# Rescheduling of the attention phase's bias, key and query loads and sample key transposes, and of the gate evacuations in the RWKV phase

A Trainium2 kernel in raw Bass, reviewed for correctness before it was run.

## The reference

~~~python
import math
import jax
import jax.numpy as jnp
from jax import lax
import numpy as np
D_MODEL = 1024
BATCH = 1
SEQ = 1024
DEPTH = 1
DEC_BATCH = 8
DEC_SEQ = 8
PAST_LEN = 2048
PAGE_SIZE = 128
HEAD_DIM = 64
A_WIDTH = D_MODEL // 2
N_HEADS_A = A_WIDTH // HEAD_DIM
IDX_HEADS = 4
IDX_DIM = 64
IDX_SCALE = (IDX_HEADS * IDX_DIM) ** -0.5
ATT_SCALE = HEAD_DIM ** -0.5
TOPK_MAX = 256
Q_BLOCK = 128
REL_BUCKETS = 32
REL_MAX_DIST = 128
HEAD_B = 64
B_WIDTH = D_MODEL // 2
N_HEADS_B = B_WIDTH // HEAD_B
D_DECAY = 64
D_AAA = 64
D_GATE = 128
GN_EPS = 64e-5
D_FF = 4 * D_MODEL
RMS_EPS = 1e-6
RWKV_SPLIT = (B_WIDTH, D_DECAY, B_WIDTH, B_WIDTH, D_AAA, D_GATE)
RWKV_COLS = 3 * B_WIDTH + D_DECAY + D_AAA + D_GATE
RWKV_OFF = 3 * A_WIDTH + IDX_HEADS * IDX_DIM + IDX_DIM + IDX_HEADS
SPLIT_SIZES = (A_WIDTH, A_WIDTH, A_WIDTH, IDX_HEADS * IDX_DIM, IDX_DIM, IDX_HEADS, RWKV_COLS, D_MODEL, D_MODEL)
N_COLS = RWKV_OFF + RWKV_COLS + 2 * D_MODEL
kernel_name = 'hybrid_dsa_rwkv7_gated_step'
def _rmsnorm(x, g):
    xf = x.astype(jnp.float32)
    y = xf * lax.rsqrt(jnp.mean(xf * xf, axis=-1, keepdims=True) + RMS_EPS)
    return (y * g.astype(jnp.float32)).astype(x.dtype)
def _split(x, sizes):
    out, off = [], 0
    for s in sizes:
        out.append(x[..., off:off + s])
        off += s
    return out
def _rel_bucket(dist):
    max_exact = REL_BUCKETS // 2
    d_f = jnp.maximum(dist, max_exact).astype(jnp.float32)
    large = max_exact + (jnp.log(d_f / max_exact) / math.log(REL_MAX_DIST / max_exact)
                         * (REL_BUCKETS - max_exact)).astype(jnp.int32)
    large = jnp.minimum(large, REL_BUCKETS - 1)
    return jnp.where(dist < max_exact, dist, large)
def _indexer_scores(q_idx, w_idx, k_idx):
    dots = jnp.einsum('bthd,bsd->bths', q_idx, k_idx).astype(jnp.float32)
    w = w_idx.astype(jnp.float32) * IDX_SCALE
    return jnp.einsum('bths,bth->bts', jax.nn.relu(dots), w)
def _sparse_attention(q, k_sel, v_sel, dist, rel_bias):
    valid = dist >= 0
    bias = rel_bias.astype(jnp.float32)[_rel_bucket(jnp.maximum(dist, 0))]
    logits = jnp.einsum('bthd,btkhd->bthk', q, k_sel).astype(jnp.float32) * ATT_SCALE
    logits = logits + jnp.moveaxis(bias, -1, -2)
    logits = jnp.where(valid[:, :, None, :], logits, -jnp.inf)
    probs = jax.nn.softmax(logits, axis=-1)
    return jnp.einsum('bthk,btkhd->bthd', probs.astype(v_sel.dtype), v_sel)
def _gather_rows(rows, idx):
    return jax.vmap(lambda r, i: r[i])(rows, idx)
def _prompt_attention(q, k, v, q_idx, w_idx, k_idx, rel_bias):
    b, s = q.shape[0], q.shape[1]
    topk = min(TOPK_MAX, s // 4)
    key_pos = jnp.arange(s)
    def block(i):
        t0 = i * Q_BLOCK
        qb = lax.dynamic_slice_in_dim(q, t0, Q_BLOCK, axis=1)
        qib = lax.dynamic_slice_in_dim(q_idx, t0, Q_BLOCK, axis=1)
        wib = lax.dynamic_slice_in_dim(w_idx, t0, Q_BLOCK, axis=1)
        q_pos = t0 + jnp.arange(Q_BLOCK)
        scores = _indexer_scores(qib, wib, k_idx)
        causal = key_pos[None, :] <= q_pos[:, None]
        scores = jnp.where(causal[None], scores, -jnp.inf)
        _, sel = lax.top_k(scores, topk)
        dist = q_pos[None, :, None] - sel
        return _sparse_attention(qb, _gather_rows(k, sel), _gather_rows(v, sel), dist, rel_bias)
    out = lax.map(block, jnp.arange(s // Q_BLOCK))
    return jnp.moveaxis(out, 0, 1).reshape(b, s, N_HEADS_A, HEAD_DIM)
def _sample_attention(q, k, v, q_idx, w_idx, k_idx, cache_k, cache_v, cache_idx_k, page_table, rel_bias):
    b, t = q.shape[0], q.shape[1]
    n_pages = page_table.shape[1]
    past = n_pages * PAGE_SIZE
    n_keys = past + t
    topk = min(TOPK_MAX, n_keys // 4)
    past_idx_k = cache_idx_k[page_table].reshape(b, past, IDX_DIM)
    all_idx_k = jnp.concatenate([past_idx_k, k_idx.astype(past_idx_k.dtype)], axis=1)
    scores = _indexer_scores(q_idx, w_idx, all_idx_k)
    q_pos = past + jnp.arange(t)
    causal = jnp.arange(n_keys)[None, :] <= q_pos[:, None]
    scores = jnp.where(causal[None], scores, -jnp.inf)
    _, sel = lax.top_k(scores, topk)
    from_past = (sel < past)[..., None, None]
    past_sel = jnp.minimum(sel, past - 1)
    phys = jax.vmap(lambda pt, i: pt[i])(page_table, past_sel // PAGE_SIZE)
    slot = past_sel % PAGE_SIZE
    new_sel = jnp.clip(sel - past, 0, t - 1)
    k_sel = jnp.where(from_past, cache_k[phys, slot], _gather_rows(k, new_sel).astype(cache_k.dtype))
    v_sel = jnp.where(from_past, cache_v[phys, slot], _gather_rows(v, new_sel).astype(cache_v.dtype))
    dist = q_pos[None, :, None] - sel
    return _sparse_attention(q, k_sel, v_sel, dist, rel_bias)
def _rwkv_branch(cur, prev, wkv0, p):
    b, t = cur.shape[0], cur.shape[1]
    mixed = cur + (prev - cur) * p['rwkv_mu']
    r, wd, k, v, ad, gd = _split(mixed, RWKV_SPLIT)
    w_log = -jax.nn.softplus(-(p['rwkv_w0'] + jnp.tanh(wd) @ p['rwkv_w2'])) - 0.5
    decay = jnp.exp(-jnp.exp(w_log.astype(jnp.float32)))
    a = jax.nn.sigmoid(p['rwkv_a0'] + ad @ p['rwkv_a2'])
    g = jax.nn.sigmoid(gd) @ p['rwkv_g2']
    def heads(z):
        return z.astype(jnp.float32).reshape(b, t, N_HEADS_B, HEAD_B)
    kk = heads(k * p['rwkv_k_k'])
    kk = kk / jnp.maximum(jnp.linalg.norm(kk, axis=-1, keepdims=True), 1e-12)
    k = k * (1 + (a - 1) * p['rwkv_k_a'])
    rh, wh, kh, vh, ah = heads(r), heads(decay), heads(k), heads(v), heads(a)
    def step(state, inp):
        r_t, w_t, k_t, v_t, a_t, b_t = inp
        sa = jnp.einsum('bhvk,bhk->bhv', state, a_t)
        state = (state * w_t[:, :, None, :] + sa[..., None] * b_t[:, :, None, :]
                 + v_t[..., None] * k_t[:, :, None, :])
        return state, jnp.einsum('bhvk,bhk->bhv', state, r_t)
    xs = tuple(jnp.moveaxis(z, 1, 0) for z in (rh, wh, kh, vh, -kk, kk * ah))
    state, ys = lax.scan(step, wkv0.astype(jnp.float32), xs)
    y = jnp.moveaxis(ys, 0, 1)
    mean = jnp.mean(y, axis=-1, keepdims=True)
    var = jnp.mean(jnp.square(y - mean), axis=-1, keepdims=True)
    yn = ((y - mean) * lax.rsqrt(var + GN_EPS)).reshape(b, t, B_WIDTH)
    yn = yn * p['rwkv_ln_w'].astype(jnp.float32) + p['rwkv_ln_b'].astype(jnp.float32)
    bonus = jnp.sum(rh * kh * p['rwkv_r_k'].astype(jnp.float32), axis=-1, keepdims=True) * vh
    out = (yn + bonus.reshape(b, t, B_WIDTH)) * g.astype(jnp.float32)
    return out.astype(cur.dtype), state
def _layer(x, shift_row, wkv0, attend, p):
    b, t = x.shape[0], x.shape[1]
    h = _rmsnorm(x, p['norm_mix'])
    proj = h @ p['w_in']
    q, k, v, q_idx, k_idx, w_idx, rw, gate_a, gate_b = _split(proj, SPLIT_SIZES)
    q = q.reshape(b, t, N_HEADS_A, HEAD_DIM)
    k = k.reshape(b, t, N_HEADS_A, HEAD_DIM)
    v = v.reshape(b, t, N_HEADS_A, HEAD_DIM)
    q_idx = q_idx.reshape(b, t, IDX_HEADS, IDX_DIM)
    att = attend(q, k, v, q_idx, w_idx, k_idx).reshape(b, t, A_WIDTH)
    prev_row = shift_row @ p['w_in'][:, RWKV_OFF:RWKV_OFF + RWKV_COLS]
    rw_prev = jnp.concatenate([prev_row[:, None, :], rw[:, :-1]], axis=1)
    rwkv_y, wkv_new = _rwkv_branch(rw, rw_prev, wkv0, p)
    merged = (jax.nn.sigmoid(gate_a) * (att @ p['w_branch_a'])
              + jax.nn.sigmoid(gate_b) * (rwkv_y @ p['w_branch_b']))
    x = x + merged @ p['w_out']
    hm = _rmsnorm(x, p['norm_mlp'])
    x = x + jnp.square(jax.nn.relu(hm @ p['w_mlp_in'])) @ p['w_mlp_out']
    return x, k, v, k_idx, wkv_new, h[:, -1]
def setup_inputs(seed: int = 0) -> dict:
    key = jax.random.key(seed)
    ks = jax.random.split(key, 32)
    n_pages = PAST_LEN // PAGE_SIZE
    n_used = DEC_BATCH * n_pages
    n_pool = n_used + max(1, n_used // 4)
    def nrm(k, shape, scale):
        return jax.random.normal(k, shape, jnp.float32) * scale
    inp = {}
    inp['x_prompt'] = nrm(ks[0], (BATCH, SEQ, D_MODEL), 1.0)
    inp['x_sample'] = nrm(ks[1], (DEC_BATCH, DEC_SEQ, D_MODEL), 1.0)
    inp['cache_k'] = nrm(ks[2], (n_pool, PAGE_SIZE, N_HEADS_A, HEAD_DIM), 1.0)
    inp['cache_v'] = nrm(ks[3], (n_pool, PAGE_SIZE, N_HEADS_A, HEAD_DIM), 1.0)
    inp['cache_idx_k'] = nrm(ks[4], (n_pool, PAGE_SIZE, IDX_DIM), 1.0)
    inp['state_wkv'] = nrm(ks[5], (DEC_BATCH, N_HEADS_B, HEAD_B, HEAD_B), 0.3)
    inp['state_shift'] = nrm(ks[6], (DEC_BATCH, D_MODEL), 1.0)
    inp['page_table'] = jax.random.permutation(ks[7], n_pool)[:n_used].reshape(DEC_BATCH, n_pages).astype(jnp.int32)
    inp['rel_bias'] = nrm(ks[8], (REL_BUCKETS, N_HEADS_A), 0.5)
    inp['norm_mix'] = 1.0 + nrm(ks[9], (D_MODEL,), 0.05)
    inp['w_in'] = nrm(ks[10], (D_MODEL, N_COLS), D_MODEL ** -0.5)
    inp['rwkv_mu'] = jax.random.uniform(ks[11], (RWKV_COLS,), jnp.float32)
    inp['rwkv_w0'] = jax.random.uniform(ks[12], (B_WIDTH,), jnp.float32, -6.0, -1.0)
    inp['rwkv_w2'] = nrm(ks[13], (D_DECAY, B_WIDTH), 0.1 * D_DECAY ** -0.5)
    inp['rwkv_a0'] = nrm(ks[14], (B_WIDTH,), 0.3)
    inp['rwkv_a2'] = nrm(ks[15], (D_AAA, B_WIDTH), D_AAA ** -0.5)
    inp['rwkv_g2'] = nrm(ks[16], (D_GATE, B_WIDTH), D_GATE ** -0.5)
    inp['rwkv_k_k'] = 0.85 + nrm(ks[17], (B_WIDTH,), 0.05)
    inp['rwkv_k_a'] = 1.0 + nrm(ks[18], (B_WIDTH,), 0.05)
    inp['rwkv_r_k'] = nrm(ks[19], (N_HEADS_B, HEAD_B), 0.1)
    inp['rwkv_ln_w'] = 1.0 + nrm(ks[20], (B_WIDTH,), 0.05)
    inp['rwkv_ln_b'] = nrm(ks[21], (B_WIDTH,), 0.02)
    inp['w_branch_a'] = nrm(ks[22], (A_WIDTH, D_MODEL), A_WIDTH ** -0.5)
    inp['w_branch_b'] = nrm(ks[23], (B_WIDTH, D_MODEL), B_WIDTH ** -0.5)
    inp['w_out'] = nrm(ks[24], (D_MODEL, D_MODEL), D_MODEL ** -0.5)
    inp['norm_mlp'] = 1.0 + nrm(ks[25], (D_MODEL,), 0.05)
    inp['w_mlp_in'] = nrm(ks[26], (D_MODEL, D_FF), D_MODEL ** -0.5)
    inp['w_mlp_out'] = nrm(ks[27], (D_FF, D_MODEL), D_FF ** -0.5)
    inp['norm_final'] = 1.0 + nrm(ks[28], (D_MODEL,), 0.05)
    return inp
def reference(x_prompt, x_sample, cache_k, cache_v, cache_idx_k, state_wkv, state_shift, page_table,
              rel_bias, norm_mix, w_in, rwkv_mu, rwkv_w0, rwkv_w2, rwkv_a0, rwkv_a2, rwkv_g2,
              rwkv_k_k, rwkv_k_a, rwkv_r_k, rwkv_ln_w, rwkv_ln_b, w_branch_a, w_branch_b, w_out,
              norm_mlp, w_mlp_in, w_mlp_out, norm_final):
    p = dict(norm_mix=norm_mix, w_in=w_in, rwkv_mu=rwkv_mu, rwkv_w0=rwkv_w0, rwkv_w2=rwkv_w2,
             rwkv_a0=rwkv_a0, rwkv_a2=rwkv_a2, rwkv_g2=rwkv_g2, rwkv_k_k=rwkv_k_k, rwkv_k_a=rwkv_k_a,
             rwkv_r_k=rwkv_r_k, rwkv_ln_w=rwkv_ln_w, rwkv_ln_b=rwkv_ln_b, w_branch_a=w_branch_a,
             w_branch_b=w_branch_b, w_out=w_out, norm_mlp=norm_mlp, w_mlp_in=w_mlp_in,
             w_mlp_out=w_mlp_out)
    def prompt_attend(q, k, v, q_idx, w_idx, k_idx):
        return _prompt_attention(q, k, v, q_idx, w_idx, k_idx, rel_bias)
    def sample_attend(q, k, v, q_idx, w_idx, k_idx):
        return _sample_attention(q, k, v, q_idx, w_idx, k_idx, cache_k, cache_v, cache_idx_k,
                                 page_table, rel_bias)
    b_p = x_prompt.shape[0]
    zero_shift = jnp.zeros((b_p, D_MODEL), x_prompt.dtype)
    zero_wkv = jnp.zeros((b_p, N_HEADS_B, HEAD_B, HEAD_B), jnp.float32)
    h_p, k_prompt, v_prompt, idxk_prompt, wkv_prompt, shift_prompt = _layer(
        x_prompt, zero_shift, zero_wkv, prompt_attend, p)
    h_s, k_sample, v_sample, idxk_sample, wkv_sample, shift_sample = _layer(
        x_sample, state_shift, state_wkv, sample_attend, p)
    y_prompt = _rmsnorm(h_p, norm_final)
    y_sample = _rmsnorm(h_s, norm_final)
    return (y_prompt, y_sample, k_prompt, v_prompt, idxk_prompt, wkv_prompt, shift_prompt,
            k_sample, v_sample, idxk_sample, wkv_sample, shift_sample)
_drawn_inputs = setup_inputs
def setup_inputs(seed=0):
    import zlib
    import numpy as np
    out = dict(_drawn_inputs(seed))
    spreads = {}
    factors = {'rwkv_w2': 8.0, 'rwkv_ln_w': 3.822, 'rwkv_ln_b': 8.0, 'rel_bias': 3.198}
    for name, (base, spread) in spreads.items():
        noise = np.random.default_rng([zlib.crc32(name.encode()), seed]).standard_normal(out[name].shape)
        drawn = base * np.exp(spread * noise) if base else spread * noise
        out[name] = jnp.asarray(drawn.astype(out[name].dtype))
    for name, factor in factors.items():
        out[name] = (out[name] * factor).astype(out[name].dtype)
    return out
~~~

## The kernel before

This version passed the check below.

Parts that the change does not touch are left out, as marked.

~~~python
import itertools
from contextlib import ExitStack
import concourse.bass as bass
import numpy as np
from concourse import mybir
F32 = mybir.dt.float32
BF16 = mybir.dt.bfloat16
I32 = mybir.dt.int32
ALU = mybir.AluOpType
ACT = mybir.ActivationFunctionType
AX = mybir.AxisListType
ds = bass.ds
D = 1024
KO = D // 128
TP = 1024
NB, ST = 8, 8
TS = NB * ST
NT = TP + TS
NTX = NT + NB
PAST, PAGE = 2048, 128
NPG = PAST // PAGE
HA, DH = 8, 64
HP = HA // 2
IH = 4
TOPK = 256
FF = 4 * D
NEG = -1.0e30
W_Q, W_K, W_V, W_QI, W_KI, W_WI = 0, 512, 1024, 1536, 1792, 1856
W_RW = 1860
W_R, W_WD, W_RK, W_RV, W_AD, W_GD = (W_RW + o for o in (0, 512, 576, 1088, 1600, 1664))
W_GA, W_GB = 3652, 4676
B_QI, B_KI, B_R, B_RK, B_RV, B_LO, B_GD, B_Q, B_K, B_V, NBLK = 0, 2, 3, 7, 11, 15, 16, 17, 21, 25, 29
CH = [(0, 384), (384, 384), (768, 320)]
CHX = [(0, 384), (384, 384), (768, 328)]
class Prog:
# ... lines 36 to 44 left out
    def sb(self, name, shape, dt=F32, stack=None):
        return (stack or self.stack).enter_context(self.nc.sbuf_tensor(self._name(name), shape, dt))
    def ps(self, name, shape, stack):
        return stack.enter_context(self.nc.psum_tensor(self._name(name), shape, F32))
    def sem(self, name):
        self.sems.append(self.counts.enter_context(self.nc.semaphore(self._name(name))))
# ... lines 51 to 68 left out
    def dram(self, name, shape, dt=F32):
        return self.nc.dram_tensor(name, shape, dt, kind="Internal").ap()
# ... lines 71 to 115 left out
NI = TP // 128
SEARCHED = [i for i in range(NI) if (i + 1) * 128 > TOPK]
S_OFF = {i: sum((j + 1) * 128 for j in SEARCHED if j < i) for i in SEARCHED}
S_ALL = sum((i + 1) * 128 for i in SEARCHED)
M_OFF = [sum((j + 1) * 128 for j in range(i)) for i in range(NI + 1)]
NKS = PAST + TS
def load_and_norm(nc, p, x_prompt, x_sample, state_shift, gain, w_in):
    own = ExitStack()
    RING = 4
# ... lines 125 to 136 left out
    N, W = NI + 1, [128] * NI + [TS]
    with own, nc.Block() as block:
# ... lines 139 to 221 left out
        def _(dve):
            V = nc.vector
# ... lines 224 to 245 left out
W_SLOTS = 4
# ... lines 247 to 252 left out
DIRECT, ROUNDS = 9, 30
# ... lines 254 to 264 left out
def project_score_select(nc, p, w_in, rel_bias, one_hot, idxk_prompt, idxk_sample, cache_idx_k, page_table, shift_prompt,
# ... lines 266 to 269 left out
    SLOTS, RING = W_SLOTS, 4
# ... lines 271 to 299 left out
    B = p.ps("first_banks", [128, 8, 512], own)
# ... lines 301 to 306 left out
    S = {n: p.sem("ps_" + n) for n in names}
# ... lines 308 to 315 left out
    NU = len(units)
    tiles = [(j, 128, p.sc[:, S_OFF[i]:S_OFF[i] + (i + 1) * 128]) for j, i in enumerate(SEARCHED)]
    tiles.append((nj - 1, TS, p.ss[0:TS, :]))
    BY_ACT = [g for g in range(NPG) if g % 3 == 2]
    BY_SP = [g for g in range(NPG) if g % 3 != 2]
    CHUNK, NEW, ITEM, PASTS, BATCH = 4.9, 46.0, 0.5, 68.0, 1.3
    PAIRS, STEP, SELECT, ROUND, FINISH = 3 * CHUNK * NBK + 0.3, 1.84, 94.0, 8.0, 7.0
    STEPS, BY_ACT2, BY_DVE2 = ("P1", "P5", "P6", "P2", "P7", "P3", "P4"), ("P1", "P5", "P6", "P4"), ("P2", "P7", "P3")
    FIRST = {"P2": "P1", "P7": "P5", "P3": "P6"}
# ... lines 325 to 347 left out
    with own, nc.Block() as block:
# ... lines 349 to 459 left out
        def _(pool):
            p.clear_last(pool)
            G = nc.gpsimd
# ... lines 463 to 465 left out
            for n, x in enumerate((low, gd)):
                pool.wait_ge(S["kept"], 3 * (4 + n))
                xs, ds_ = (t[:, TP:NT].rearrange("p (b t) -> p b t", b=NB) for t in (x, dif))
                ch.mark(G.tensor_tensor(dif[:, 1:TP], x[:, 0:TP - 1], x[:, 1:TP], ALU.subtract))
# ... lines 470 to 472 left out
                ch.done(G.tensor_scalar(dif[:, :], dif[:, :], mul[:, n:n + 1], None, ALU.mult))
                G.tensor_tensor(x[:, 0:NT], x[:, 0:NT], dif[:, :], ALU.add).then_inc(S["mixed"], 1)
                pool.wait_ge(S["mixed"], n + 1)
            pool.wait_ge(S["vec_in"], 16 * 13)
            ch.done(G.tensor_scalar(p.vec[:, :, 10], p.vec[:, :, 3], -1.0, 1.0, ALU.mult, ALU.add))
            ch.done(G.tensor_scalar(p.vec[:, :, 11:14], p.vec[:, :, 7:10], -1.0, 1.0, ALU.mult, ALU.add))
        @block.tensor
        def _(pe):
            MM = nc.tensor.matmul
            def project():
                loads = [0] * SLOTS
                for n, (parts, width, _) in enumerate(blocks):
                    loads[n % SLOTS] += len(parts)
                    wk = w[:, n % SLOTS, :].rearrange("p (k c) -> p k c", k=KO)
                    for c, (t0, m) in enumerate(CHX):
                        q = 3 * n + c
                        for half in range(2):
# ... lines 490 to 492 left out
                            if half == 0 and q >= 2:
                                pe.wait_ge(S["kept"], q - 1)
                            for k in range(4 * half, 4 * half + 4):
                                ins = MM(B[0:width, 6 + q % 2, 0:m], wk[:, k, 0:width], p.hT[:, k, t0:t0 + m],
# ... lines 497 to 513 left out
            def turn_kw():
                for g in range(3):
                    yield 17.0 + 1.2 * g
                    if g == 0:
                        pe.wait_ge(S["kept"], 3)
                    if g == 2:
                        pe.wait_ge(S["kw_rows"], 1)
# ... lines 521 to 525 left out
            def dots_new():
                for u, (i, h, c, n) in enumerate(units):
                    yield NEW + ITEM * u
                    if u == 0:
                        pe.wait_ge(S["ki_in"], 32)
                        pe.wait_ge(S["kept"], 9)
                        pe.wait_ge(S["kw_rows"], 3)
                        pe.wait_ge(S["last_kept"], 1)
# ... lines 534 to 580 left out
            def project_pairs():
# ... lines 582 to 584 left out
                for u in range(NPR):
# ... lines 586 to 589 left out
                    for step in STEPS:
                        for c in range(2):
                            yield unit_key(u, step, c)
                            if step == "P1" and c == 0:
# ... lines 594 to 596 left out
                                if u == 1:
                                    pe.wait_ge(S["kept"], 3 * NBK)
                            if step == "P5" and c == 0:
                                pe.wait_ge(S["u_summed"], u + 1)
# ... lines 601 to 613 left out
        def _(act):
            def keep():
                for n, (_, width, blk) in enumerate(blocks):
                    m_ = n - 5
                    for c, (t0, m) in enumerate(CHX):
# ... lines 619 to 627 left out
                        else:
                            dst = stage[:, m_ % 2, :]
                            if c == 0 and m_ >= 2:
                                act.wait_ge(stored[m_ % 2], 16 * (m_ // 2))
                        nc.scalar.copy(dst[:, t0:t0 + m], B[0:width, 6 + q % 2, 0:m]).then_inc(S["kept"], 1)
                    if n in (3, 4):
                        continue
                    act.wait_ge(S["kept"], 3 * n + 3)
                    sem = S["kw_stored"] if n == 0 else S["q_stored"] if n < 3 else stored[m_ % 2]
                    act.dma_start(p.proj[blk, 0:width, :], dst).then_inc(sem, 16)
            def keep_last():
                yield 10.5
# ... lines 640 to 647 left out
            def relu():
                for u, (i, h, c, n) in enumerate(units):
# ... lines 650 to 656 left out
                    nc.scalar.activation(rel[0:m, u % RING, 0:n], B[0:m, u % RING, 0:n], ACT.Relu).then_inc(S["relued"], 1)
            def keep_keys():
                for b in range(NB):
                    for half in range(2):
# ... lines 661 to 665 left out
            def bend():
                for n, (x, func) in enumerate(((low[0:64, 0:NT], ACT.Tanh), (gd[:, 0:NT], ACT.Sigmoid))):
                    yield PASTS + NB * BATCH + 30.0 + 10.0 * n
                    act.wait_ge(S["mixed"], n + 1)
                    nc.scalar.activation(x, x, func).then_inc(S["bent"], 1)
                    act.wait_ge(S["bent"], n + 1)
                    act.dma_start(p.proj[(B_LO, B_GD)[n]], (low, gd)[n][:, :]).then_inc(S["lora_kept"], 16)
            def keep_pairs():
                for u in range(NPR):
# ... lines 675 to 702 left out
        def _(dve):
            V = nc.vector
# ... lines 705 to 708 left out
            ch.done(V.memset(p.hi[TS:128, nj - 1:nj], 0.0))
            V.memset(eb[:, :, NE:NW], 0.0).then_inc(S["nb_sub"], 1)
            dve.wait_ge(S["nb_in"], 32)
            V.tensor_copy(rbb[:, :, :], rb[:, :].rearrange("p (h o) -> p h o", o=1).to_broadcast([BUCKETS, HA, 128]))\
# ... lines 713 to 724 left out
            for u, (i, h, c, n) in enumerate(units):
# ... lines 726 to 729 left out
                if h:
                    dve.wait_ge(S["added"], u if i == NI or (i + 1) * 128 <= 512 else u - 1)
                    V.scalar_tensor_tensor(out=acc, in0=rel[0:m, u % RING, 0:n], scalar=wt, in1=acc, op0=ALU.mult,
                                           op1=ALU.add).then_inc(S["added"], 1)
# ... lines 734 to 863 left out
RD = -float(np.exp(-0.5))
VECS = ("w0", "a0", "k_k", "k_a", "r_k", "ln_w", "ln_b", "mu_r", "mu_k", "mu_v")
CK = 64
NC = TP // CK
SERIES, LV = 3, 2
def rwkv_constants():
# ... lines 870 to 895 left out
    return np.ascontiguousarray(np.concatenate(list(parts.values()), 1)), at
def weave(*streams):
    ahead = [[next(s), n, s] for n, s in enumerate(streams)]
    while ahead:
# ... lines 900 to 904 left out
def rwkv(nc, p, a, wkv_prompt, wkv_sample, const_d):
# ... lines 906 to 957 left out
    B = p.ps("rwkv_banks", [128, 8, 512], own)
    GB, FB, SB, WXB, EB, TB, YB = 0, 1, 2, 3, 4, 6, 7
    AB, IB, SA = (2, 4, 2, 4), (7, 5), (3, 5)
    MADE = 2 + 2 * SERIES + 2 * LV + 2
    NU = 2 * KO * len(CH)
# ... lines 963 to 970 left out
    S = {n: p.sem("rw_" + n) for n in names}
# ... lines 972 to 974 left out
    WHOLE = {"pe_za": (1, 2, 3), "pe_zb": (4, 5, 3), "pe_ss": (7, 1, 2), "gn_mean": (FB, YB, EB), "gn_var": (FB, YB, EB),
             "pe_g": (SB, WXB, 5), "pe_bon": ()}
    HS = [slice(64 * h, 64 * h + 64) for h in range(2)]
    Q = [slice(32 * q, 32 * q + 32) for q in range(4)]
    CROSS = ((0, 0), (1, 1), (0, 1), (1, 0))
# ... lines 980 to 984 left out
    T = 118.0
    SERIES_AT, LEVEL, LAST, GROUP, SAMPLE = 6.0, 30.0, 46.0, 52.0, 88.0
# ... lines 987 to 1020 left out
    with own, nc.Block() as block:
        @block.sync
        def _(sp):
            def load(i, n):
                dst, blk = {"raw_k": (raw[1], B_RK), "raw_r": (raw[0], B_R), "raw_v": (raw[2], B_RV)}[n]
                sp.dma_start(dst[:, :], p.proj[blk + i]).then_inc(S[n], 16)
            def load_states(i):
                if i:
# ... lines 1029 to 1062 left out
            def next_rows():
# ... lines 1064 to 1066 left out
                for dst, blk in ((ahead[0], B_V), (ahead[1], B_K), (ahead[2], B_Q)):
                    sp.dma_start(dst, p.proj[blk, :, 0:NT]).then_inc(S["next_rows"], 16)
                yield T * HP - 4.0
                sp.wait_ge(S["so_kept"], HP)
# ... lines 1071 to 1076 left out
            load(0, "raw_k")
            sp.dma_start(low[:, :], p.proj[B_LO, :, 0:NT]).then_inc(S["lora_in"], 16)
            sp.dma_start(w2a2[0:64, :], a["rwkv_w2"]).then_inc(S["lora_in"], 16)
            sp.dma_start(w2a2[64:128, :], a["rwkv_a2"]).then_inc(S["lora_in"], 16)
            load(0, "raw_r")
            sp.dma_start(cst[:, :], const_d).then_inc(S["once_in"], 16)
            load(0, "raw_v")
            sp.dma_start(gd[:, :], p.proj[B_GD, :, 0:NT]).then_inc(S["once_in"], 16)
            sp.dma_start(g2[:, :], a["rwkv_g2"]).then_inc(S["once_in"], 16)
            load_states(0)
# ... lines 1087 to 1097 left out
        def _(pe):
            MM = nc.tensor.matmul
# ... lines 1100 to 1121 left out
            def clear(b):
                if b in emptied:
                    pe.wait_ge(*emptied.pop(b))
            def side(i, in_round, made, kept, left, right):
                if 0 <= in_round < HP:
                    pe.wait_ge(S["a_kept"], in_round * 8 + 8)
# ... lines 1128 to 1243 left out
            def turn(i, t):
# ... lines 1245 to 1249 left out
                else:
# ... lines 1251 to 1253 left out
                    else:
                        pe.wait_ge(S["gate_kept"], early)
                tok = slice(t * 128, t * 128 + 128)
                for n, src in enumerate((kt[:, tok], bt[:, tok], v[:, tok], ar[:, 0, tok])):
# ... lines 1258 to 1480 left out
        def _(act):
# ... lines 1482 to 1485 left out
                    .then_inc(gate_w[n % 2], 16)
            def load_h(c_):
                t0, w = CH[c_]
                for half in range(2):
                    ks = slice(half * KO // 2, (half + 1) * KO // 2)
                    act.dma_start(hc[:, ks, 0:w], p.h_d[ks, :, t0:t0 + w].rearrange("k p t -> p k t"))\
                        .then_inc(h_in[half], 16)
            def gates():
                for n in range(NU):
                    yield gate_keys[n * KO + KO - 1] + (4.5 if gate_keys[n * KO] < 0 else 0.9)
                    c_, m = divmod(n, 2 * KO)
                    t0, w = CH[c_]
                    act.wait_ge(S["gate_made"], n + 1)
                    if m == 2 * KO - 1 and c_ + 1 < len(CH):
                        load_h(c_ + 1)
                    if n >= 2:
                        act.wait_ge(gate_out[n % 2], 16 * (n // 2))
                    nc.scalar.activation(gr[:, n % 2, 0:w], B[:, gate_bank(n), 0:w], ACT.Sigmoid).then_inc(S["gate_kept"], 1)
                    if n + 2 < NU:
# ... lines 1505 to 1512 left out
            def decays():
                for i in range(HP):
# ... lines 1515 to 1521 left out
                    for c_, (t0, w) in enumerate(CH):
                        yield prelude_at(i, 21.0 + 0.7 * c_, 10.0 + 0.7 * c_)
                        act.wait_ge(S["pe_zb"], i * 3 + c_ + 1)
                        nc.scalar.activation(av[:, t0:t0 + w], B[:, beside("pe_zb", i)[c_], 0:w], ACT.Sigmoid,
                                             bias=vec[:, i, 1:2]).then_inc(S["act_zb"], 1)
            def keys():
                for i in range(HP):
                    yield prelude_at(i, 10.0, 0.5)
# ... lines 1530 to 1687 left out
        def _(dve):
            V = nc.vector
            ch = Chain(dve, S["dve"])
            def mixed(x_, part, rest, parts):
                dve.wait_ge(S["shifted"], parts)
                ch.mark(V.tensor_scalar(x_[:, 0:1], x_[:, 0:1], rest, None, ALU.mult))
# ... lines 1694 to 1702 left out
            def prelude():
                for i in range(HP):
# ... lines 1705 to 1757 left out
                    yield prelude_at(i, 117.0, 61.0)
                    mixed(raw[2], c2, vs[:, 13:14], 9 * i + 9).then_inc(S["v_mixed"], 1)
                    ch.wait()
            def bonuses():
# ... lines 1762 to 1969 left out
BUCKETS, MAX_DIST = 32, 128
NE, NW = 383, 384
SCALE = DH ** -0.5
# ... lines 1973 to 1979 left out
P_CHUNKS = [[(c, min(512, (t + 1) * 128 - c)) for c in range(0, (t + 1) * 128, 512)] for t in range(NI)]
P_BEFORE = [sum(len(c) for c in P_CHUNKS[:t]) for t in range(NI + 1)]
P_STEP = [sum(s + 2 for s in range(t)) for t in range(NI + 1)]
def attention(nc, p, k_prompt, v_prompt, k_sample, v_sample, cache_k, cache_v, page_table):
# ... lines 1984 to 1996 left out
    NQ, QP = 4, NPG // 4
    W = QP * PAGE
# ... lines 1999 to 2012 left out
    L = p.ps("logits_ps", [128, 2, 512], own)
    O = p.ps("att_ps", [128, 512], own)
    R = p.ps("turned_or_scored_ps", [128, 4, 512], own)
    M = p.ps("sample_att_ps", [128, 512], own)
    OS, BK = M[:, 0:128], M[:, 128:256]
    head = 128 * NW
    turns = [("v", g) for g in range(3)] + [("k", g) for g in range(3)]
    for t_ in range(NI):
        turns += [("p", t_, h_, g) for h_ in range(2) for g in range((t_ + 4) // 4)]
    number = {t: n for n, t in enumerate(turns)}
    NTURN, NP, NCH = len(turns), len(turns) - 6, P_BEFORE[NI]
    names = ("bias_in", "near_zero", "in_q", "in_k", "in_v", "scaled", "chunk_made", "chunk_kept", "kept", "mixed",
             "exped", "turned", "turn_kept", "diag", "out_made", "out_kept", "rows_out", "dve",
             "new_q", "new_k", "new_v", "v_zero", "vn_turned", "vn_made", "q_zero", "q_made", "mk_zero", "pr_zero", "k_turned",
             "kt_act", "kt_dve", "scored", "scored_new", "masked", "masked_new", "max_made", "s_exped", "p_turned",
             "p_act", "p_dve", "v_used", "out", "rows", "back", "done", "mk_in")
    S = {n: p.sem("at_" + n) for n in names}
    k_in = [p.sem(f"at_k_in{j}") for j in range(3)]
    v_in = [p.sem(f"at_v_in{j}") for j in range(NQ)]
    HS = [slice(64 * h, 64 * h + 64) for h in range(2)]
    bank = {}
# ... lines 2034 to 2041 left out
    with own, nc.Block() as block:
        @block.sync
        def _(sp):
            pages = {}
            def prompt():
                for i in range(HP):
                    if i:
                        yield 2.11 * i - 0.5
                        sp.wait_ge(S["turned"], (i - 1) * NTURN + 3)
                        sp.dma_start(v[:, :], p.proj[B_V + i, :, 0:NT]).then_inc(S["in_v"], 16)
                        yield 2.11 * i - 0.01
                        sp.wait_ge(S["chunk_made"], 2 * i * NCH)
                        sp.dma_start(k[:, :], p.proj[B_K + i, :, 0:NT]).then_inc(S["in_k"], 16)
                        sp.dma_start(q[:, :], p.proj[B_Q + i, :, 0:NT]).then_inc(S["in_q"], 16)
                    yield 2.11 * i + 0.3
                    sp.wait_ge(S["turn_kept"], i * NTURN + 6)
                    for rows, o_p, o_s in ((vr, v_prompt, v_sample), (kr, k_prompt, k_sample)):
                        o_p = o_p.rearrange("b t h d -> (b t) (h d)")[:, i * 128:i * 128 + 128]
                        o_s = o_s.rearrange("b t h d -> (b t) (h d)")[:, i * 128:i * 128 + 128]
                        sp.dma_start(o_p.rearrange("(n p) c -> p n c", p=128), rows[:, 0:NI, :])\
                            .then_inc(S["rows_out"], 16)
                        sp.dma_start(o_s, rows[0:TS, NI, :]).then_inc(S["rows_out"], 16)
            def keys():
                for J in range(NB * NQ):
                    b, j = divmod(J, NQ)
# ... lines 2067 to 2071 left out
                    for g in range(QP):
                        n = b * NPG + j * QP + g
                        pages[n] = sp.value_load(ids[0:1, n:n + 1], min_val=0, max_val=cache_k.shape[0] - 1)
                        sp.dma_start(kp[J % 3][:, g, :],
                                     cache_k[ds(pages[n], 1), :, :, :].rearrange("a p h d -> (a p) (h d)"))\
                            .then_inc(k_in[J % 3], 16)
            def values():
                for b in range(NB):
                    for j in range(NQ):
# ... lines 2081 to 2083 left out
                        for g in range(j * QP, j * QP + QP):
                            page = pages[b * NPG + g] if b * NPG + g in pages else sp.value_load(
                                ids[0:1, b * NPG + g:b * NPG + g + 1], min_val=0, max_val=cache_k.shape[0] - 1)
                            sp.dma_start(vp[:, g, :],
                                         cache_v[ds(page, 1), :, :, :].rearrange("a p h d -> (a p) (h d)"))\
                                .then_inc(v_in[j], 16)
            def new_rows():
                for key, dst, blk, name in ((-0.42, qa, B_Q, "new_q"), (0.2, va, B_V, "new_v"), (0.3, ka, B_K, "new_k")):
                    yield key
                    sp.dma_start(dst[:, :, :], p.proj[blk:blk + HP, :, TP:NT].rearrange("c p t -> p c t"))\
                        .then_inc(S[name], 16)
            def masks():
                for b in range(NB):
                    yield b - 0.03 if b else 0.05
                    if b == 0:
                        sp.wait_ge(S["mk_zero"], 1)
                    if b:
                        sp.wait_ge(S["masked_new"], b)
                    for c in range(HP):
                        sp.dma_start(mk[32 * c:32 * c + 16, :], p.msk_d[b]).then_inc(S["mk_in"], 16)
            weave(prompt(), keys(), values(), masks(), new_rows())
            sp.wait_ge(S["rows_out"], 64 * HP)
        @block.gpsimd
        def _(pool):
            nc.gpsimd.memset(p.near_k[:, :], 0.0).then_inc(S["near_zero"], 1)
            pool.wait_ge(S["near_zero"], 1)
            nc.gpsimd.memset(mk[:, :], 0.0).then_inc(S["mk_zero"], 1)
            pool.wait_ge(S["mk_zero"], 1)
            nc.gpsimd.memset(pr[:, NPG, :], 0.0).then_inc(S["pr_zero"], 1)
            pool.wait_ge(S["pr_zero"], 1)
            p.clear_last(pool)
            pool.wait_ge(S["bias_in"], 16 * (1 + HA))
            for u in range(2 * NI * HP):
                i, t, h = u // (2 * NI), (u // 2) % NI, u % 2
                if u >= 3:
                    pool.wait_ge(S["kept"], u - 2)
                w = min(256, (t + 1) * 128)
                nc.gpsimd.tensor_tensor(mb[:, u % 3, 0:w], p.mask[:, M_OFF[t + 1] - w:M_OFF[t + 1]],
                                        p.near[:, 2 * i + h, 256 - w:256], ALU.add).then_inc(S["mixed"], 1)
        @block.tensor
        def _(pe):
            MM = nc.tensor.matmul
            left = []
            def take(key, kept, count):
                if len(left) >= 4:
                    pe.wait_ge(*left[len(left) - 4])
# ... lines 2130 to 2134 left out
            def logits(G, n):
                i, t = divmod(G, NI)
                if t == 0:
                    if i:
                        pe.wait_ge(S["in_k"], i * 16)
                    pe.wait_ge(S["scaled"], i + 1)
                c, w = P_CHUNKS[t][n]
                Q = i * NCH + P_BEFORE[t] + n
                if Q:
                    pe.wait_ge(S["chunk_kept"], 2 * Q)
                for h in range(2):
                    MM(L[:, h, 0:w], q[HS[h], t * 128:t * 128 + 128], k[HS[h], c:c + w], start=True, stop=True)\
                        .then_inc(S["chunk_made"], 1)
            def turn_probs(G, h, g):
                i, t = divmod(G, NI)
# ... lines 2150 to 2165 left out
            def spread_inverse(G):
# ... lines 2167 to 2169 left out
                ins.then_inc(S["out_made"], 1)
            def prompt():
                for i in range(HP):
                    for m, (name, rows) in enumerate((("v", v), ("k", k))):
# ... lines 2174 to 2203 left out
            def turn_keys(b, j, c):
                J = b * NQ + j
# ... lines 2206 to 2214 left out
            def scores(b, j):
                J = b * NQ + j
# ... lines 2217 to 2264 left out
                yield 0.62
                pe.wait_ge(S["new_v"], 16)
                to = take("values", S["vn_made"], 1)
                for c in range(HP):
                    ins = nc.tensor.transpose(to[0:TS, c * 128:c * 128 + 128], va[:, c, :], p.ident[:, :])
                ins.then_inc(S["vn_turned"], 1)
            def sample():
                for b in range(NB):
                    for j in range(NQ):
                        for c in range(HP):
                            yield b + 0.2 * j + 0.05 * c
                            turn_keys(b, j, c)
            def compare():
                for b in range(NB):
                    for j in range(NQ):
                        yield b + (0.30, 0.52, 0.72, 0.92)[j]
                        scores(b, j)
                    yield b + 0.93
                    scores_new(b)
            def attend():
                for b in range(NB):
                    for q_ in range(5):
                        yield b + 1.10 + 0.04 * q_
                        turn_sample_probs(b, q_)
                    for q_ in range(5):
                        yield b + 1.34 + 0.012 * q_
                        sample_values(b, q_)
                    yield b + 1.44
                    turn_back(b)
            weave(prompt(), sample(), new_values(), compare(), attend())
        @block.scalar
        def _(act):
            act.dma_start(p.near[:, :, :], bass.AP(p.bias_d.tensor, 127, [[NW - 1, 128], [head, HA], [1, 256]]))\
                .then_inc(S["bias_in"], 16)
            act.wait_ge(S["near_zero"], 1)
            for n in range(HA):
                r0 = 32 * (n // 2) + ST * (n % 2)
                act.dma_start(p.near_k[r0:r0 + ST, :],
                              bass.AP(p.bias_d.tensor, n * head + 127, [[NW - 1, ST], [1, 128 + ST]]))\
                    .then_inc(S["bias_in"], 16)
            def keep_turned(i, key):
                n = i * NTURN + number[key]
                act.wait_ge(S["turned"], n + 1)
                if key[0] in "vk":
                    a = min(4, NI + 1 - 4 * key[1])
                    w = 128 if key[1] < 2 else TS
                    rows = vr if key[0] == "v" else kr
                    if i and key[1] == 0:
                        act.wait_ge(S["rows_out"], 64 * i)
# ... lines 2314 to 2325 left out
            def exp(u):
                t = (u // 2) % NI
                n = (t + 1) * 128
                s = u % (2 * NI)
                act.wait_ge(S["kept"], u + 1)
                nc.scalar.activation(lg[:, u % 4, 0:n], lg[:, u % 4, 0:n], ACT.Exp, bias=ng[:, s:s + 1],
                                     accum_out=sm[:, s:s + 1]).then_inc(S["exped"], 1)
            def prompt():
                for i in range(HP):
                    for m, name in enumerate("vk"):
                        for g in range(3):
                            yield 2.11 * i + 0.03 * (3 * m + g) + 0.001
                            keep_turned(i, (name, g))
                            if m == 0 and g == 2:
                                if i:
                                    act.wait_ge(S["in_q"], i * 16)
                                nc.scalar.mul(q[:, 0:TP], q[:, 0:TP], SCALE).then_inc(S["scaled"], 1)
                    for h in range(2):
                        yield 2.11 * i + 0.19
# ... lines 2345 to 2350 left out
                                keep_turned(i, ("p", t, h, g))
                        if t + 1 < NI:
                            for h in range(2):
                                yield tile_key(G, 0.9 + 0.05 * h)
                                exp(2 * G + 2 + h)
            def keep_keys():
                for J in range(NB * NQ):
                    b, j = divmod(J, NQ)
                    for c in (1, 3):
                        yield b + 0.2 * j + 0.05 * c + 0.001
                        act.wait_ge(S["k_turned"], J * HP + c + 1)
                        if J >= 2:
                            act.wait_ge(S["scored"], J - 1)
                        nc.scalar.copy(ktb[:, J % 2, c, :], R[:, bank["keys", J, c], :]).then_inc(S["kt_act"], 1)
            def probs():
                yield 0.621
                act.wait_ge(S["vn_turned"], 1)
                act.wait_ge(S["v_zero"], 1)
                nc.scalar.copy(vn[0:TS, :], R[0:TS, bank["values"], :]).then_inc(S["vn_made"], 1)
                for b in range(NB):
                    yield b + 1.0
                    act.wait_ge(S["max_made"], b + 1)
                    nc.scalar.activation(ls[:, b % 2, :], ls[:, b % 2, :], ACT.Exp, bias=ngs[:, b % 2:b % 2 + 1],
                                         accum_out=sms[:, b % 2:b % 2 + 1]).then_inc(S["s_exped"], 1)
                    for q_ in (1, 3):
                        yield b + 1.10 + 0.04 * q_ + 0.001
                        act.wait_ge(S["p_turned"], b * 5 + q_ + 1)
                        if b:
                            act.wait_ge(S["out"], b)
                        nc.scalar.copy(pr[:, q_ * QP:q_ * QP + QP, :].rearrange("p g c -> p (g c)"),
                                       R[:, bank["probs", b, q_], :]).then_inc(S["p_act"], 1)
            weave(prompt(), keep_keys(), probs())
        @block.vector
        def _(dve):
            V = nc.vector
            ch = Chain(dve, S["dve"])
            V.memset(vn[:, :], 0.0).then_inc(S["v_zero"], 1)
            V.memset(qb[:, :, :, :], 0.0).then_inc(S["q_zero"], 1)
            dve.wait_ge(S["new_q"], 16)
            dve.wait_ge(S["q_zero"], 1)
            for h in range(2):
# ... lines 2392 to 2394 left out
            def keep_chunk(G, n, h):
# ... lines 2396 to 2398 left out
                Q = i * NCH + P_BEFORE[t] + n
                dve.wait_ge(S["chunk_made"], 2 * Q + h + 1)
                dve.wait_ge(S["mixed"], u + 1)
                if n == 0 and u >= 4:
                    i_, t_ = divmod(G - 2, NI)
# ... lines 2404 to 2407 left out
                for m, a, b, near in mine:
# ... lines 2409 to 2411 left out
                    if m != mine[-1][0]:
                        ch.mark(ins)
                ins.then_inc(S["chunk_kept"], 1)
                if n + 1 < len(P_CHUNKS[t]):
                    return
                s = u % (2 * NI)
                dve.wait_ge(S["chunk_kept"], 2 * Q + h + 1)
                ch.wait()
                last = mx[:, h, 0:1]
# ... lines 2421 to 2423 left out
                elif len(cut) == 2:
                    last = mx[:, h, 1:2]
                V.tensor_scalar(ng[:, s:s + 1], mx[:, h, 0:1], last, -1.0, ALU.max, ALU.mult).then_inc(S["kept"], 1)
            def inverse(u):
                s = u % (2 * NI)
# ... lines 2429 to 2431 left out
            def out(G):
# ... lines 2433 to 2435 left out
                V.tensor_tensor(p.att_t[:, i, t * 128:t * 128 + 128], O[:, 0:128], rb[:, :], ALU.mult)\
                    .then_inc(S["out_kept"], 1)
            def prompt():
                for i in range(HP):
                    for h in range(2):
                        yield 2.11 * i + 0.18 + 0.001
                        keep_chunk(i * NI, 0, h)
                    for G in range(i * NI, i * NI + NI):
# ... lines 2444 to 2457 left out
                        out(G)
            def keep_keys():
                for J in range(NB * NQ):
                    b, j = divmod(J, NQ)
                    for c in (0, 2):
                        yield b + 0.2 * j + 0.05 * c + 0.001
                        dve.wait_ge(S["k_turned"], J * HP + c + 1)
                        if J >= 2:
                            dve.wait_ge(S["scored"], J - 1)
                        V.tensor_copy(ktb[:, J % 2, c, :], R[:, bank["keys", J, c], :]).then_inc(S["kt_dve"], 1)
            def mask(b, j):
                J = b * NQ + j
                s = b % 2
                dve.wait_ge(S["scored"], J + 1)
                X = R[:, bank["scores", b, j], :]
                if j == 0:
                    dve.wait_ge(S["mk_in"], (b + 1) * 16 * HP)
                    if b >= 2:
                        dve.wait_ge(S["p_turned"], (b - 1) * 5)
                if j == NQ - 1:
                    if b == 0:
                        dve.wait_ge(S["bias_in"], 16 * (1 + HA))
                    tail = X[:, W - 128:W]
                    ch.done(V.tensor_tensor(tail, tail, p.near_k[:, 0:128], ALU.add))
                V.tensor_tensor_reduce(out=ls[:, s, j * W:j * W + W], in0=X, in1=mk[:, j * W:j * W + W],
                                       scale=1.0, scalar=NEG, op0=ALU.add, op1=ALU.max, accum_out=mxs[:, s, j:j + 1])\
                    .then_inc(S["masked"], 1)
            def mask_new(b):
                s = b % 2
                dve.wait_ge(S["scored_new"], b + 1)
                X = R[:, bank["new", b], :]
# ... lines 2489 to 2504 left out
            def attend():
                for b in range(NB):
                    for q_ in (0, 2, 4):
# ... lines 2508 to 2511 left out
                        X = R[:, bank["probs", b, q_], :]
# ... lines 2513 to 2533 left out
class Halves:
    SLOTS, SUMS = 3, 2
    STEPS = ("P1", "P2", "P5", "P6", "P3", "P7", "P4")
    BANK = {"P1": 0, "P2": 1, "P5": 2, "P6": 0, "P3": 2, "P7": 0, "P4": 0}
    OPENS = ("P1", "P2", "P5")
    BY_ACT = ("P1", "P5", "P6", "P4")
    BEFORE = {"P2": "P1", "P3": "P6", "P7": "P5"}
# ... lines 2541 to 2571 left out
    def sum_weights(self, dve, ch, u):
        V = self.nc.vector
# ... lines 2574 to 2626 left out
def merge_and_mlp(nc, p, x1, w_a, w_b, w_out, gain, w_1, w_2):
    own = ExitStack()
    H2, R, LO, HI = KO // 2, FF // D, slice(0, 544), slice(544, 1088)
    A, BR, OUT, ML = 0, H2, 2 * H2, 3 * H2
    N = ML + R * KO
# ... lines 2632 to 2654 left out
    with own, nc.Block() as block:
# ... lines 2656 to 2731 left out
        def _(act):
# ... lines 2733 to 2738 left out
            act.wait_ge(g_in, 16)
            def scaled(n):
                nc.scalar.mul(hm[:, n, :], x1[:, n, :], g[:, n:n + 1]).then_inc(hm_made, 1)
            n_sq = 0
# ... lines 2743 to 2768 left out
        def _(dve):
            V = nc.vector
# ... lines 2771 to 2876 left out
def norm_rows_out(nc, p, x, gain, y_prompt, y_sample):
# ... lines 2878 to 2889 left out
    N = NI + 1
    W = [128] * NI + [TS]
    with own, nc.Block() as block:
# ... lines 2893 to 2897 left out
        def _(pe):
            for n in range(N):
                if n >= 4:
                    pe.wait_ge(kept, n - 3)
                for k in range(KO):
                    ins = nc.tensor.transpose(ps[0:W[n], n % 4, k * 128:k * 128 + 128],
# ... lines 2904 to 2920 left out
        def _(dve):
            ch = Chain(dve, chain)
            dve.wait_ge(gain_in, 16)
            for n in range(N):
# ... lines 2925 to 2928 left out
                nc.vector.scalar_tensor_tensor(out=rows[0:W[n], n % 4, :], in0=ps[0:W[n], n % 4, :],
                                               scalar=rv[0:W[n], n:n + 1], in1=gain_rows[0:W[n], :], op0=ALU.mult,
                                               op1=ALU.mult).then_inc(kept, 1)
        @block.sync
        def _(sp):
            sp.dma_start(gain_rows[:, :], bass.AP(gain.tensor, 0, [[0, 128], [1, D]])).then_inc(gain_in, 16)
            for n in range(N):
                sp.wait_ge(kept, n + 1)
                dst = yp[n * 128:n * 128 + 128, :] if n < NI else ys
                sp.dma_start(dst, rows[0:W[n], n % 4, :]).then_inc(out[n % 4], 16)
            for s in range(4):
                sp.wait_ge(out[s], 16 * len(range(s, N, 4)))
def hybrid_step(nc, a, o, const_d, one_hot):
# ... lines 2942 to 2950 left out
    with stack:
# ... lines 2952 to 2958 left out
        with ExitStack() as first:
            p.w_ready = [p.stack.enter_context(nc.semaphore(f"w_first{n}")) for n in range(W_SLOTS)]
            p.x_stored = [p.stack.enter_context(nc.semaphore(f"x_stored{n}")) for n in range(2)]
# ... lines 2962 to 2984 left out
_INS = ["x_prompt", "x_sample", "cache_k", "cache_v", "cache_idx_k", "state_wkv", "state_shift", "page_table",
# ... lines 2986 to 2988 left out
_OUTS = {"y_prompt": (1, TP, D), "y_sample": (NB, ST, D), "k_prompt": (1, TP, HA, DH), "v_prompt": (1, TP, HA, DH),
# ... lines 2990 to 2992 left out
def kernel(**inputs):
# ... lines 2994 to 2999 left out
    for name in _INS:
        arr = _np.ascontiguousarray(inputs[name])
        arrays[f"in_{name}"] = arr
        args[name] = nc.dram_tensor(f"in_{name}", arr.shape, _mybir.dt.from_np(arr.dtype), kind="ExternalInput").ap()
    arrays["rwkv_constants"], _ = rwkv_constants()
    arrays["bucket_one_hot"] = bucket_one_hot()
    consts = [nc.dram_tensor(n, arrays[n].shape, F32, kind="ExternalInput").ap()
              for n in ("rwkv_constants", "bucket_one_hot")]
    outs = {n: nc.dram_tensor(f"out_{n}", shape, F32, kind="ExternalOutput").ap() for n, shape in _OUTS.items()}
# ... lines 3009 to 3012 left out
~~~

## The change

The change moves work between queues so that the attention phase starts sooner and stalls less. The eight small `near_k` loads move from the scalar queue to the sync queue, and the large `near` load gets its own semaphore, so the Pool engine can begin mixing masks without waiting for the small loads. The next pair's K and Q loads move to the scalar queue, sample key transposes are issued two at a time, and the scalar engine's odd-column copies move forward to match. In the RWKV phase the last gate units get the same longer evacuation lag that the first ones have.

~~~diff
--- before.py
+++ after.py
@@ -1491,9 +1491,9 @@
                     act.dma_start(hc[:, ks, 0:w], p.h_d[ks, :, t0:t0 + w].rearrange("k p t -> p k t"))\
                         .then_inc(h_in[half], 16)
             def gates():
                 for n in range(NU):
-                    yield gate_keys[n * KO + KO - 1] + (4.5 if gate_keys[n * KO] < 0 else 0.9)
+                    yield gate_keys[n * KO + KO - 1] + (4.5 if n < early or n >= late else 0.9)
                     c_, m = divmod(n, 2 * KO)
                     t0, w = CH[c_]
                     act.wait_ge(S["gate_made"], n + 1)
                     if m == 2 * KO - 1 and c_ + 1 < len(CH):
@@ -2020,9 +2020,9 @@
     for t_ in range(NI):
         turns += [("p", t_, h_, g) for h_ in range(2) for g in range((t_ + 4) // 4)]
     number = {t: n for n, t in enumerate(turns)}
     NTURN, NP, NCH = len(turns), len(turns) - 6, P_BEFORE[NI]
-    names = ("bias_in", "near_zero", "in_q", "in_k", "in_v", "scaled", "chunk_made", "chunk_kept", "kept", "mixed",
+    names = ("bias_in", "near_in", "near_zero", "in_q", "in_k", "in_v", "scaled", "chunk_made", "chunk_kept", "kept", "mixed",
              "exped", "turned", "turn_kept", "diag", "out_made", "out_kept", "rows_out", "dve",
              "new_q", "new_k", "new_v", "v_zero", "vn_turned", "vn_made", "q_zero", "q_made", "mk_zero", "pr_zero", "k_turned",
              "kt_act", "kt_dve", "scored", "scored_new", "masked", "masked_new", "max_made", "s_exped", "p_turned",
              "p_act", "p_dve", "v_used", "out", "rows", "back", "done", "mk_in")
@@ -2048,12 +2048,8 @@
                     if i:
                         yield 2.11 * i - 0.5
                         sp.wait_ge(S["turned"], (i - 1) * NTURN + 3)
                         sp.dma_start(v[:, :], p.proj[B_V + i, :, 0:NT]).then_inc(S["in_v"], 16)
-                        yield 2.11 * i - 0.01
-                        sp.wait_ge(S["chunk_made"], 2 * i * NCH)
-                        sp.dma_start(k[:, :], p.proj[B_K + i, :, 0:NT]).then_inc(S["in_k"], 16)
-                        sp.dma_start(q[:, :], p.proj[B_Q + i, :, 0:NT]).then_inc(S["in_q"], 16)
                     yield 2.11 * i + 0.3
                     sp.wait_ge(S["turn_kept"], i * NTURN + 6)
                     for rows, o_p, o_s in ((vr, v_prompt, v_sample), (kr, k_prompt, k_sample)):
                         o_p = o_p.rearrange("b t h d -> (b t) (h d)")[:, i * 128:i * 128 + 128]
@@ -2100,9 +2096,17 @@
                     if b:
                         sp.wait_ge(S["masked_new"], b)
                     for c in range(HP):
                         sp.dma_start(mk[32 * c:32 * c + 16, :], p.msk_d[b]).then_inc(S["mk_in"], 16)
-            weave(prompt(), keys(), values(), masks(), new_rows())
+            def near_of_sample():
+                yield 0.06
+                sp.wait_ge(S["near_zero"], 1)
+                for n in range(HA):
+                    r0 = 32 * (n // 2) + ST * (n % 2)
+                    sp.dma_start(p.near_k[r0:r0 + ST, :],
+                                 bass.AP(p.bias_d.tensor, n * head + 127, [[NW - 1, ST], [1, 128 + ST]]))\
+                        .then_inc(S["bias_in"], 16)
+            weave(prompt(), keys(), values(), masks(), new_rows(), near_of_sample())
             sp.wait_ge(S["rows_out"], 64 * HP)
         @block.gpsimd
         def _(pool):
             nc.gpsimd.memset(p.near_k[:, :], 0.0).then_inc(S["near_zero"], 1)
@@ -2111,9 +2115,9 @@
             pool.wait_ge(S["mk_zero"], 1)
             nc.gpsimd.memset(pr[:, NPG, :], 0.0).then_inc(S["pr_zero"], 1)
             pool.wait_ge(S["pr_zero"], 1)
             p.clear_last(pool)
-            pool.wait_ge(S["bias_in"], 16 * (1 + HA))
+            pool.wait_ge(S["near_in"], 16)
             for u in range(2 * NI * HP):
                 i, t, h = u // (2 * NI), (u // 2) % NI, u % 2
                 if u >= 3:
                     pool.wait_ge(S["kept"], u - 2)
@@ -2270,11 +2274,12 @@
                 ins.then_inc(S["vn_turned"], 1)
             def sample():
                 for b in range(NB):
                     for j in range(NQ):
-                        for c in range(HP):
+                        for c in range(0, HP, 2):
                             yield b + 0.2 * j + 0.05 * c
                             turn_keys(b, j, c)
+                            turn_keys(b, j, c + 1)
             def compare():
                 for b in range(NB):
                     for j in range(NQ):
                         yield b + (0.30, 0.52, 0.72, 0.92)[j]
@@ -2294,15 +2299,9 @@
             weave(prompt(), sample(), new_values(), compare(), attend())
         @block.scalar
         def _(act):
             act.dma_start(p.near[:, :, :], bass.AP(p.bias_d.tensor, 127, [[NW - 1, 128], [head, HA], [1, 256]]))\
-                .then_inc(S["bias_in"], 16)
-            act.wait_ge(S["near_zero"], 1)
-            for n in range(HA):
-                r0 = 32 * (n // 2) + ST * (n % 2)
-                act.dma_start(p.near_k[r0:r0 + ST, :],
-                              bass.AP(p.bias_d.tensor, n * head + 127, [[NW - 1, ST], [1, 128 + ST]]))\
-                    .then_inc(S["bias_in"], 16)
+                .then_inc(S["near_in"], 16)
             def keep_turned(i, key):
                 n = i * NTURN + number[key]
                 act.wait_ge(S["turned"], n + 1)
                 if key[0] in "vk":
@@ -2356,9 +2355,9 @@
             def keep_keys():
                 for J in range(NB * NQ):
                     b, j = divmod(J, NQ)
                     for c in (1, 3):
-                        yield b + 0.2 * j + 0.05 * c + 0.001
+                        yield b + 0.2 * j + 0.05 * (c - 1) + 0.001
                         act.wait_ge(S["k_turned"], J * HP + c + 1)
                         if J >= 2:
                             act.wait_ge(S["scored"], J - 1)
                         nc.scalar.copy(ktb[:, J % 2, c, :], R[:, bank["keys", J, c], :]).then_inc(S["kt_act"], 1)
@@ -2378,9 +2377,15 @@
                         if b:
                             act.wait_ge(S["out"], b)
                         nc.scalar.copy(pr[:, q_ * QP:q_ * QP + QP, :].rearrange("p g c -> p (g c)"),
                                        R[:, bank["probs", b, q_], :]).then_inc(S["p_act"], 1)
-            weave(prompt(), keep_keys(), probs())
+            def next_pair():
+                for i in range(1, HP):
+                    yield 2.11 * i - 0.01
+                    act.wait_ge(S["chunk_made"], 2 * i * NCH)
+                    act.dma_start(k[:, :], p.proj[B_K + i, :, 0:NT]).then_inc(S["in_k"], 16)
+                    act.dma_start(q[:, :], p.proj[B_Q + i, :, 0:NT]).then_inc(S["in_q"], 16)
+            weave(next_pair(), prompt(), keep_keys(), probs())
         @block.vector
         def _(dve):
             V = nc.vector
             ch = Chain(dve, S["dve"])
@@ -2475,9 +2480,9 @@
                     if b >= 2:
                         dve.wait_ge(S["p_turned"], (b - 1) * 5)
                 if j == NQ - 1:
                     if b == 0:
-                        dve.wait_ge(S["bias_in"], 16 * (1 + HA))
+                        dve.wait_ge(S["bias_in"], 16 * HA)
                     tail = X[:, W - 128:W]
                     ch.done(V.tensor_tensor(tail, tail, p.near_k[:, 0:128], ALU.add))
                 V.tensor_tensor_reduce(out=ls[:, s, j * W:j * W + W], in0=X, in1=mk[:, j * W:j * W + W],
                                        scale=1.0, scalar=NEG, op0=ALU.add, op1=ALU.max, accum_out=mxs[:, s, j:j + 1])\
~~~

## The check

The check is the build for the chip, then a run in the instruction-level simulator with its race detector on. The run must end, and the outputs must be finite and agree with the reference within bounds. The ways it can end:

A. it passes
B. a data race: two accesses to the same memory (SBUF, PSUM or DRAM) that nothing orders, a PSUM bank conflict among them
C. a semaphore race: a wait that different increments can meet, or an increment or clear that is not ordered with a wait and can change what the wait sees
D. deadlock or hang: instructions wait on each other for ever, whether the build finds the cycle, the simulator stops, or the run times out
E. NaN or inf turns up in an output or on the way
F. wrong values: finite, but they differ from the reference by more than the check allows
G. a read of memory that was never written or still holds another tile's data, or an access out of bounds
H. the build refuses the kernel: no space, an operand or instruction that the hardware rules do not allow, or a check of the builder such as low-precision accumulation
I. the chip stops the program with an error

## The review, before the run

**Bias semaphores.** The `near` load now raises `near_in` by 16 once, and Pool waits `pool.wait_ge(S["near_in"], 16)`. `bias_in` is raised only by the eight `near_k` loads, 8 × 16 = 128, and the vector engine waits for `16 * HA` = 128. A leftover wait for 144 would hang, but both visible waiters were changed. `mask_new` follows `mask(b, 3)` on the same engine. Each wait asks for the full total. That matters because the Trainium skill's DMA page says an intermediate count does not tell which bytes have landed.

**`near_k` overwrite.** Pool's memset raises `near_zero`, and `near_of_sample` waits for it before its loads. At key 0.06 it follows the first mask load at 0.05, which waits only for `mk_zero`. Both memsets open Pool's program and depend on nothing. The use at `j == NQ - 1` comes much later.

**K and Q reload.** The scalar engine waits `chunk_made >= 2 * i * NCH`, so every logits matmul of the previous pair has finished reading `k` and `q`. The previous in-place scale of `q` is ordered through `scaled`, the tensor engine and `chunk_made`. The K transposes precede the logits in tensor order. `in_k` and `in_q` still rise by 16 per pair, as their waits expect.

**Can that wait lock the scalar engine?** It sits at 2.10, 4.21 and 6.32. The final tile's logits need score slots freed by tile 5, whose exponentials and turned copies should have smaller scalar keys. `exp(2 * G + 2 + h)` shows that tile 7's exponentials run during tile 6. Nothing needed appears to lie behind the wait. The scale that needs `in_q` is at `2.11 * i + 0.061`, after the load on the same queue.

**Paired key transposes.** `c` and `c + 1` now share a key K. The vector engine empties the even one at K + 0.001. The scalar engine empties the odd one at `0.05 * (c - 1) + 0.001`, also K + 0.001. `k_turned` still rises in column order, so `J * HP + c + 1` stays right.

The four-bank ring makes each take wait for the copy four takes back. A tight place is `b + 0.10`, where two key turns meet the previous batch's first probability turn. That is three takes, with copies about 0.001 later. The wait on `scored` for `J - 1` needs scores of `J - 2`. For `j` = 0, 1, 2 and 3 those precede the keys by 0.28, 0.28, 0.10 and 0.08. Bank numbers are recorded while the tensor program is built, before the readers look them up.

**PSUM.** The Trainium skill's PSUM page calls simultaneous access by two engines to one bank and quadrant an error. `take` still holds each bank until its copy has finished, and the paired copies read different banks.

**Gate lag.** This deserves the least trust. `late` is not defined in the shown lines. The change uses it beside `early`, which the tensor program already uses, so it is probably defined nearby. A missing name would stop the build.

The later key also delays, for late units, the scalar work after an evacuation: whatever follows `if n + 2 < NU`, probably the weight load for unit `n + 2`. If late units shared one bank, or came closer than the 4.5 lag allows, the tensor engine could wait for an evacuation sitting behind a scalar item that needs later tensor work.

The early units use the same lag and pass. The late ones probably fall where the next pair's prelude is gone. Counts and `gr` slots stay in order of `n`, so only a cycle could break this.

**Other.** One semaphore is added, 53 to 54 in this phase. No arithmetic, shape or access pattern changes, and the moved loads use the same patterns. The scalar queue already issues DMAs.

Chances: A 76%, B 4%, C 2%, D 11%, E 1%, F 1%, G 1%, H 4%, I 0%.

Forecast: A.

## The result

The version passed the check. It also gave the right result on a Trainium2 chip.

## Which parts matter

Each of these was run through the same check:

- the change without its part at lines 2104 to 2115 (from `weave(prompt(), keys(), values(), masks(), new_rows())`) of the kernel before: deadlocked ("DeadlockException: Deadlock detected! / simulate(): machine quiescent with 56 timeline(s) still parked — deadlock: /   core 0 I-14836: parked on SemWait { wait: SyncWait { sync_type: semaphore, id: 153, ant_name: Some("at_k_turned"), wait_mode: sem_ge_imm, wait_value: Some(8), wait_reg: None }, receive_overhead_ns: 0 }")
- the change without its part at lines 2382 to 2479 (from `weave(prompt(), keep_keys(), probs())`) of the kernel before: deadlocked ("DeadlockException: Deadlock detected! / simulate(): machine quiescent with 57 timeline(s) still parked — deadlock: /   core 0 I-15078: parked on SemWait { wait: SyncWait { sync_type: semaphore, id: 147, ant_name: Some("at_masked_new"), wait_mode: sem_ge_imm, wait_value: Some(1), wait_reg: None }, receive_overhead_ns: 0 }")

## Why

**Bias counts: what the runs decide.** `near_in` is raised once, by 16, and Pool waits `pool.wait_ge(S["near_in"], 16)`. `bias_in` is raised by the eight `near_k` loads, 8 × 16 = 128, and the vector engine waits `dve.wait_ge(S["bias_in"], 16 * HA)` = 128. Each wait is for the full total. The Trainium skill, "DMA: Bandwidth & Descriptors", says that only the full count means all data has landed.

**First run, part 2104 to 2115 left out.** This removes `near_of_sample` and restores Pool's wait for 144. The scalar engine no longer raises `bias_in` either, so its total is 0.
- In Pool's program that wait stands before the loop that raises `mixed`.
- In the vector program, `keep_chunk` for pair 0, tile 0 has key 0.181. It waits on `mixed` ahead of the J = 1 key copies at 0.201 and 0.301.
- The vector engine therefore waits for Pool, and Pool waits for an increment that no instruction makes. This is a missing increment, not a cycle.

The printed waiter, `at_k_turned` at 8, is downstream. The scalar copy for J = 1, c = 3 asks for 1 × 4 + 3 + 1 = 8, but its key 0.301 lies behind the scalar step at 0.19, whose left-out lines probably hold the first exponentials, which wait on `kept`. Lines 2067 to 2071 of the sync engine's `keys()` are left out and may hold the same number, so the sync engine is the likelier waiter, but this is not settled.

**Second run, part 2382 to 2479 left out.** This removes `next_pair` and restores the vector wait for 144, while the loads still give 128.
- In the vector program that wait stands in `mask(0, 3)`. `mask_new(0)` needs `scored_new`, whose matmuls have the later key 0.93.
- In the sync program, `masks()` at b = 1 has key 0.97 and waits `sp.wait_ge(S["masked_new"], b)`, which is 1. It matches the printed waiter.
- The sync engine thus waits for the vector engine, which is 16 short.

The missing K and Q loads would also park `pe.wait_ge(S["in_k"], i * 16)`, but only at pair 1, whose keys lie near 2.11. The printed value 1 fits the count slip, so this run does not test `next_pair` by itself.

**K and Q reload.** `NCH` is 4 × 1 + 4 × 2 = 12 chunks, so `act.wait_ge(S["chunk_made"], 2 * i * NCH)` waits for 24, 48 and 72. That is every logits matmul of the earlier pairs, two per chunk. The next reader of `q` on the scalar engine, at `2.11 * i + 0.061`, waits `in_q` after the load at `2.11 * i - 0.01` in the same queue. A smaller count would not by itself prove that the operands are no longer being read (not run). The passing run shows that the blocking wait closes no cycle on the scalar queue.

**`near_k` clear before load.** `sp.wait_ge(S["near_zero"], 1)` orders Pool's memset before the eight loads. In the printed key order it is a second guard: `masks()` at 0.05 already waits for `mk_zero` on the same queue, and Pool raises `mk_zero` after its own wait for `near_zero`. The explicit wait keeps the order if those keys move (dropping it was not run).

**Paired key transposes.** The tensor engine turns `c` and `c + 1` at one key. The scalar copy moves to `0.05 * (c - 1) + 0.001`, beside the vector copy. `k_turned` still counts in column order, so `J * HP + c + 1` holds. Leaving the scalar key at its old place was not run.

**Gate lag.** Only the emission key in `gates()` changes. The waits and counts per `n` stay the same. The build shows that `late` exists; its value is not printed. Reverting this part alone was not run. The kernel before passed with the shorter lag, and no other hunk touches `rwkv()`, so nothing shown makes the longer lag necessary for correctness.

## On a chip

The version also gave the right result on a Trainium2 chip, by the result shown. One run does not measure the timing margin of the moved loads; their safety rests on the waits before them (`chunk_made`, `near_zero`) and on waits for full DMA counts, as explained above.

## The review in hindsight

The forecast was right. The step that carried it was the recount: "A leftover wait for 144 would hang, but both visible waiters were changed." The two runs with a part left out each restore one of those waits for 144, and both deadlocked.

The K and Q argument was sound: it named the full `chunk_made` count and the order of `in_q` on the same queue. Its check for a lock ended at "Nothing needed appears to lie behind the wait", since some keys are left out above; the passing run closed it.

The review gave its least trust to the gate lag and the undefined-looking `late`. The pass shows that the name exists and that no cycle forms. No run singles that part out, so that worry was neither misplaced nor confirmed as the riskiest place.

## What to carry to other kernels

When a change moves some of a semaphore's increments to another semaphore or queue, recount the new total and check it against every waiter on every engine. Both runs above that kept an old total in one waiter deadlocked. The waiter a tool prints may be far downstream, so compare each semaphore's total increments with its largest wait before following the chain. For DMA loads, wait for the full total, because an intermediate count does not say which bytes have landed.
